# Start-up of the transposed x tiles shared between two engines, PE warm-up transposes, activation-table preloads, and an earlier gate transpose and eviction

A Trainium2 kernel in raw Bass, reviewed for correctness before it was run.

## The reference

~~~python
import numpy as np
import jax, jax.numpy as jnp
from jax import lax
D_MODEL = 1024
BATCH = 1
SEQ = 512
DEPTH = 2
D_MIX = D_MODEL
D_LRU = D_MIX // 2
H_LRU = 8
LRU_BLK = D_LRU // H_LRU
CONV_W = 4
LRU_C = 8.0
D_NSA = D_MIX - D_LRU
HEAD_DIM = 64
N_HEADS = D_NSA // HEAD_DIM
N_KV = 2
GROUP = N_HEADS // N_KV
KV_W = N_KV * HEAD_DIM
CMP_LEN = 32
CMP_STRIDE = 16
CMP_HID = 256
SLC_BLK = 64
SLC_TOPK = 16
WINDOW = 512
WIN_QBLK = 128
SLC_QBLK = 64
ROPE_THETA = 10000.0
EPS = 1e-6
NEG = -1e30
FORCE_BONUS = 1e4
SCALE = HEAD_DIM ** -0.5
D_IN = 2 * D_LRU + 2 * D_NSA + 6 * KV_W + 3 * N_HEADS
kernel_name = 'hymba_griffin_nsa_hybrid'
F32 = jnp.float32
def rmsnorm(x, g):
    xf = x.astype(F32)
    y = xf * lax.rsqrt(jnp.mean(xf * xf, axis=-1, keepdims=True) + EPS)
    return (y * g.astype(F32)).astype(x.dtype)
def rope_tables(seq):
    inv = 1.0 / (ROPE_THETA ** (jnp.arange(0, HEAD_DIM, 2, dtype=F32) / HEAD_DIM))
    ang = jnp.arange(seq, dtype=F32)[:, None] * inv[None, :]
    return jnp.cos(ang), jnp.sin(ang)
def apply_rope(t, cos, sin):
    x1, x2 = jnp.split(t.astype(F32), 2, axis=-1)
    c = cos[None, :, None, :]
    s = sin[None, :, None, :]
    return jnp.concatenate([x1 * c - x2 * s, x2 * c + x1 * s], axis=-1).astype(t.dtype)
def causal_depthwise_conv(u, w, b):
    out = lax.conv_general_dilated(u, w[:, None, :].astype(u.dtype), window_strides=(1,), padding=[(CONV_W - 1, 0)], dimension_numbers=('NWC', 'WIO', 'NWC'), feature_group_count=u.shape[-1])
    return out + b
def rg_lru(u, wa, ba, wi, bi, lam):
    B, S, _ = u.shape
    uf = u.astype(F32)
    uh = uf.reshape(B, S, H_LRU, LRU_BLK)
    r = jax.nn.sigmoid(jnp.einsum('bshi,hij->bshj', uh, wa.astype(F32)).reshape(B, S, D_LRU) + ba.astype(F32))
    i = jax.nn.sigmoid(jnp.einsum('bshi,hij->bshj', uh, wi.astype(F32)).reshape(B, S, D_LRU) + bi.astype(F32))
    log_a = -LRU_C * r * jax.nn.softplus(-lam.astype(F32))
    a = jnp.exp(log_a)
    drive = jnp.sqrt(-jnp.expm1(2.0 * log_a)) * (i * uf)
    def combine(lhs, rhs):
        a1, b1 = lhs
        a2, b2 = rhs
        return a1 * a2, a2 * b1 + b2
    _, h = lax.associative_scan(combine, (a, drive), axis=1)
    return h
def compress(kv, pos, w1, w2):
    B, S, Hk, dh = kv.shape
    n_sub = S // CMP_STRIDE
    ratio = CMP_LEN // CMP_STRIDE
    nc = n_sub - ratio + 1
    sub = kv.reshape(B, n_sub, CMP_STRIDE, Hk, dh)
    blocks = jnp.concatenate([sub[:, r:r + nc] for r in range(ratio)], axis=2)
    blocks = blocks + pos[None, None, :, None, :]
    flat = jnp.moveaxis(blocks, 3, 2).reshape(B, nc, Hk, CMP_LEN * dh)
    return jax.nn.silu(flat @ w1) @ w2
def cmp_attention(q, kc, vc):
    B, S, H, dh = q.shape
    nc = kc.shape[1]
    qg = q.reshape(B, S, N_KV, GROUP, dh)
    s = jnp.einsum('bskgd,bckd->bkgsc', qg, kc, preferred_element_type=F32) * SCALE
    t = jnp.arange(S)
    blk_end = jnp.arange(nc) * CMP_STRIDE + CMP_LEN - 1
    valid = blk_end[None, :] <= t[:, None]
    s = jnp.where(valid, s, NEG)
    p = jnp.where(valid, jax.nn.softmax(s, axis=-1), 0.0)
    o = jnp.einsum('bkgsc,bckd->bskgd', p, vc.astype(F32)).reshape(B, S, H, dh)
    return o, p
def selection_indices(p_cmp, seq):
    nc = p_cmp.shape[-1]
    n_slc = seq // SLC_BLK
    c0 = np.arange(nc)[:, None] * CMP_STRIDE
    j0 = np.arange(n_slc)[None, :] * SLC_BLK
    overlap = np.clip(np.minimum(c0 + CMP_LEN, j0 + SLC_BLK) - np.maximum(c0, j0), 0, None) / CMP_LEN
    m = jnp.asarray(overlap, dtype=F32)
    p_slc = jnp.einsum('bkgsc,cj->bksj', p_cmp, m)
    cur = (jnp.arange(seq) // SLC_BLK)[:, None]
    jj = jnp.arange(n_slc)[None, :]
    forced = (jj == 0) | (jj == cur) | (jj == cur - 1)
    score = jnp.where(forced, p_slc + FORCE_BONUS, p_slc)
    score = jnp.where(jj <= cur, score, NEG)
    k = min(SLC_TOPK, n_slc)
    top_s, idx = lax.top_k(score, k)
    return idx, top_s > NEG / 2
def slc_attention(q, k, v, idx, ok):
    B, S, H, dh = q.shape
    n_slc = S // SLC_BLK
    kk = idx.shape[-1]
    nq = S // SLC_QBLK
    kb = jnp.moveaxis(k.reshape(B, n_slc, SLC_BLK, N_KV, dh), 3, 1)
    vb = jnp.moveaxis(v.reshape(B, n_slc, SLC_BLK, N_KV, dh), 3, 1)
    qc = jnp.moveaxis(q.reshape(B, nq, SLC_QBLK, N_KV, GROUP, dh), 1, 0)
    ic = jnp.moveaxis(idx.reshape(B, N_KV, nq, SLC_QBLK, kk), 2, 0)
    okc = jnp.moveaxis(ok.reshape(B, N_KV, nq, SLC_QBLK, kk), 2, 0)
    tc = jnp.arange(S).reshape(nq, SLC_QBLK)
    gather = jax.vmap(jax.vmap(lambda blocks, ix: blocks[ix]))
    def one_block(args):
        qb, ib, okb, tb = args
        ks = gather(kb, ib)
        vs = gather(vb, ib)
        s = jnp.einsum('bqkgd,bkqnpd->bkgqnp', qb, ks, preferred_element_type=F32) * SCALE
        tok = ib[..., None] * SLC_BLK + jnp.arange(SLC_BLK)
        mask = okb[..., None] & (tok <= tb[None, None, :, None, None])
        s = jnp.where(mask[:, :, None], s, NEG)
        p = jax.nn.softmax(s.reshape(B, N_KV, GROUP, SLC_QBLK, kk * SLC_BLK), axis=-1).reshape(s.shape)
        return jnp.einsum('bkgqnp,bkqnpd->bqkgd', p, vs.astype(F32))
    out = lax.map(one_block, (qc, ic, okc, tc))
    return jnp.moveaxis(out, 0, 1).reshape(B, S, H, dh)
def win_attention(q, k, v):
    B, S, H, dh = q.shape
    nb = S // WIN_QBLK
    nback = WINDOW // WIN_QBLK
    pad = ((0, 0), (WINDOW, 0), (0, 0), (0, 0))
    kp = jnp.pad(k, pad).reshape(B, nb + nback, WIN_QBLK, N_KV, dh)
    vp = jnp.pad(v, pad).reshape(B, nb + nback, WIN_QBLK, N_KV, dh)
    kw = jnp.concatenate([kp[:, j:j + nb] for j in range(nback + 1)], axis=2)
    vw = jnp.concatenate([vp[:, j:j + nb] for j in range(nback + 1)], axis=2)
    qb = q.reshape(B, nb, WIN_QBLK, N_KV, GROUP, dh)
    s = jnp.einsum('bnqkgd,bnpkd->bnkgqp', qb, kw, preferred_element_type=F32) * SCALE
    n_idx = jnp.arange(nb)[:, None]
    tq = n_idx * WIN_QBLK + jnp.arange(WIN_QBLK)[None, :]
    tk = n_idx * WIN_QBLK - WINDOW + jnp.arange((nback + 1) * WIN_QBLK)[None, :]
    diff = tq[:, :, None] - tk[:, None, :]
    mask = (diff >= 0) & (diff < WINDOW) & (tk[:, None, :] >= 0)
    s = jnp.where(mask[None, :, None, None], s, NEG)
    p = jax.nn.softmax(s, axis=-1)
    return jnp.einsum('bnkgqp,bnpkd->bnqkgd', p, vw.astype(F32)).reshape(B, S, H, dh)
def hybrid_layer(x, g, w_in, conv_w, conv_b, wa, ba, wi, bi, lam, pos_k, pos_v, kw1, kw2, vw1, vw2, w_out, cos, sin):
    B, S, _ = x.shape
    h = rmsnorm(x, g)
    z = h @ w_in
    splits = [int(c) for c in np.cumsum([D_LRU, D_LRU, D_NSA, D_NSA, KV_W, KV_W, KV_W, KV_W, KV_W, KV_W])]
    u_lru, g_lru, q, g_nsa, kc, vc, ks, vs, kwn, vwn, gate_logits = jnp.split(z, splits, axis=-1)
    y_lru = rg_lru(causal_depthwise_conv(u_lru, conv_w, conv_b), wa, ba, wi, bi, lam)
    heads = lambda t: t.reshape(B, S, N_KV, HEAD_DIM)
    q = q.reshape(B, S, N_HEADS, HEAD_DIM)
    o_cmp, p_cmp = cmp_attention(q, compress(heads(kc), pos_k, kw1, kw2), compress(heads(vc), pos_v, vw1, vw2))
    idx, ok = selection_indices(p_cmp, S)
    q_rot = apply_rope(q, cos, sin)
    o_slc = slc_attention(q_rot, apply_rope(heads(ks), cos, sin), heads(vs), idx, ok)
    o_win = win_attention(q_rot, apply_rope(heads(kwn), cos, sin), heads(vwn))
    gates = jax.nn.sigmoid(gate_logits.astype(F32)).reshape(B, S, N_HEADS, 3)
    y_nsa = (gates[..., 0:1] * o_cmp + gates[..., 1:2] * o_slc + gates[..., 2:3] * o_win).reshape(B, S, D_NSA)
    y = jnp.concatenate([y_lru * jax.nn.silu(g_lru.astype(F32)), y_nsa * jax.nn.silu(g_nsa.astype(F32))], axis=-1).astype(x.dtype)
    return x + y @ w_out
def setup_inputs(seed: int = 0) -> dict:
    key = jax.random.key(seed)
    ks = jax.random.split(key, 20)
    nrm = lambda k, shape, scale: jax.random.normal(k, shape, dtype=F32) * scale
    u = jax.random.uniform(ks[7], (DEPTH, D_LRU), dtype=F32, minval=0.9, maxval=0.999)
    a0 = u ** (1.0 / LRU_C)
    return {
        'x': nrm(ks[0], (BATCH, SEQ, D_MODEL), 1.0),
        'norm_g': 1.0 + nrm(ks[1], (DEPTH, D_MODEL), 0.02),
        'w_in': nrm(ks[2], (DEPTH, D_MODEL, D_IN), D_MODEL ** -0.5),
        'conv_w': nrm(ks[3], (DEPTH, CONV_W, D_LRU), CONV_W ** -0.5),
        'conv_b': nrm(ks[4], (DEPTH, D_LRU), 0.02),
        'lru_wa': nrm(ks[5], (DEPTH, H_LRU, LRU_BLK, LRU_BLK), LRU_BLK ** -0.5),
        'lru_ba': nrm(ks[6], (DEPTH, D_LRU), 0.02),
        'lru_wi': nrm(ks[8], (DEPTH, H_LRU, LRU_BLK, LRU_BLK), LRU_BLK ** -0.5),
        'lru_bi': nrm(ks[9], (DEPTH, D_LRU), 0.02),
        'lru_lambda': jnp.log(a0) - jnp.log1p(-a0),
        'cmp_pos_k': nrm(ks[10], (DEPTH, CMP_LEN, HEAD_DIM), 0.1),
        'cmp_pos_v': nrm(ks[11], (DEPTH, CMP_LEN, HEAD_DIM), 0.1),
        'cmp_k_w1': nrm(ks[12], (DEPTH, CMP_LEN * HEAD_DIM, CMP_HID), (CMP_LEN * HEAD_DIM) ** -0.5),
        'cmp_k_w2': nrm(ks[13], (DEPTH, CMP_HID, HEAD_DIM), CMP_HID ** -0.5),
        'cmp_v_w1': nrm(ks[14], (DEPTH, CMP_LEN * HEAD_DIM, CMP_HID), (CMP_LEN * HEAD_DIM) ** -0.5),
        'cmp_v_w2': nrm(ks[15], (DEPTH, CMP_HID, HEAD_DIM), CMP_HID ** -0.5),
        'w_out': nrm(ks[16], (DEPTH, D_MIX, D_MODEL), D_MIX ** -0.5),
        'final_g': 1.0 + nrm(ks[17], (D_MODEL,), 0.02),
    }
def reference(x, norm_g, w_in, conv_w, conv_b, lru_wa, lru_ba, lru_wi, lru_bi, lru_lambda, cmp_pos_k, cmp_pos_v, cmp_k_w1, cmp_k_w2, cmp_v_w1, cmp_v_w2, w_out, final_g):
    cos, sin = rope_tables(x.shape[1])
    h = x
    for l in range(DEPTH):
        h = hybrid_layer(h, norm_g[l], w_in[l], conv_w[l], conv_b[l], lru_wa[l], lru_ba[l], lru_wi[l], lru_bi[l], lru_lambda[l], cmp_pos_k[l], cmp_pos_v[l], cmp_k_w1[l], cmp_k_w2[l], cmp_v_w1[l], cmp_v_w2[l], w_out[l], cos, sin)
    return rmsnorm(h, final_g)
_drawn_inputs = setup_inputs
def setup_inputs(seed=0):
    import zlib
    import numpy as np
    out = dict(_drawn_inputs(seed))
    spreads = {}
    factors = {'norm_g': 4.944,
     'lru_ba': 8.0,
     'lru_bi': 8.0,
     'cmp_pos_k': 8.0,
     'cmp_pos_v': 3.366,
     'final_g': 2.875}
    for name, (base, spread) in spreads.items():
        noise = np.random.default_rng([zlib.crc32(name.encode()), seed]).standard_normal(out[name].shape)
        drawn = base * np.exp(spread * noise) if base else spread * noise
        out[name] = __import__('jax').numpy.asarray(drawn.astype(out[name].dtype))
    for name, factor in factors.items():
        out[name] = (out[name] * factor).astype(out[name].dtype)
    return out
~~~

## The kernel before

This version passed the check below.

Parts that the change does not touch are left out, as marked.

~~~python
from contextlib import ExitStack
import numpy as np
import concourse.bass as bass
from concourse import mybir
F32, F32R, BF16 = mybir.dt.float32, mybir.dt.float32r, mybir.dt.bfloat16
ALU, ACT, AX = mybir.AluOpType, mybir.ActivationFunctionType, mybir.AxisListType
P = 128
D_MODEL, SEQ, DEPTH = 1024, 512, 2
D_LRU = D_NSA = 512
LRU_BLK, CONV_W = 64, 4
HD, N_KV, GROUP = 64, 2, 4
CMP_LEN, CMP_STRIDE, CMP_HID = 32, 16, 256
EPS, BIG = 1e-6, 1e30
KT = D_MODEL // P
TT = SEQ // P
CT = D_LRU // P
NC = SEQ // CMP_STRIDE - CMP_LEN // CMP_STRIDE + 1
NPAIR = CMP_LEN // 2
NBLK = N_KV * NC
NCOL = NBLK + 2
HT = CMP_HID // P
COL_U, COL_GL, COL_Q, COL_GN = 0, 512, 1024, 1536
COL_KC, COL_VC, COL_KS, COL_VS, COL_KW, COL_VW, COL_GATE = 2048, 2176, 2304, 2432, 2560, 2688, 2816
N_GATE, GATE_COLS = 24, 32
PG, PFG, PCW, PCB, PBA, PBI, PLAM, NPAR = 0, 16, 24, 56, 64, 72, 80, 88
N_STAGE, N_RING, N_PT, N_E, N_SWP = 4, 3, 3, 6, 2
N_PAIR_COL = 2 * P
FIRST_PIECES = (5, 6)
ROUND_PIECES = ((3,) * 4 + (2,) * 14 + (1,) * 6, (4,) * 4 + (3,) * 12 + (2,) * 8)
SECOND_PIECES, ROUND_AHEAD, TILE_GAP = 2, 2, 12
X_AHEAD = 3
FIRST, SECOND, LAST = "kc", "vc", "vw"
GROUPS = [(0, 0), (0, 1), (0, 2), (1, 2), (1, 0), (1, 1), (2, 0), (2, 2), (2, 1), (3, 2), (3, 0), (3, 1)]
def group_order(i):
    return [group for group in GROUPS if group[0] == i]
def group_end(key):
    if key[0] == "C":
        return (key[1], 2) if key[2] == 1 else None
    return key[1:3] if key[3:] == (1, key[1]) else None
def probs_before(i, b, pair):
    if i == 0:
        return []
    if i == 1 or (i, b) == (2, 0):
# ... lines 44 to 74 left out
def attention(l):
# ... lines 76 to 95 left out
    def put_later(steps):
# ... lines 97 to 107 left out
        while n < len(steps) or any(at >= n for at in due):
# ... lines 109 to 139 left out
            n += 1
            if n >= len(steps) and waiting and not any(at >= n for at in due):
                due[waiting[0][0]] = []
        return out
# ... lines 144 to 176 left out
def schedule():
    s = []
    for l in range(DEPTH):
# ... lines 180 to 189 left out
        if l == 0:
            add(*(("XT", m) for m in range(X_AHEAD)))
            for k in range(KT + 4):
# ... lines 193 to 198 left out
                if k == KT + 1:
                    add(("PAR",))
            add(("Z", "kc"), ("HI",), ("Z", "vc"), ("HI",), ("LO",), ("LO",))
            z("u0", (("RB",),))
            add(("EV", "kc"), ("EV", "vc"), ("FLAT", 0), ("SOFT0",), ("EV", "u0"), ("LO",), ("CONV", 0), ("SOFT1",))
        else:
            z("kc")
            add(("SS",), ("LO",))
            z("vc")
            add(("RB",), ("EV", "kc"), ("EV", "vc"), ("LO",), ("FLAT", 0))
            z("u0")
            add(("EV", "u0"), ("LO",), ("CONV", 0))
        z("u1")
        c1(0, 0, 1)
        add(("EV", "u1"), ("LO",), ("CONV", 1), ("GATES", 0))
        z("ks")
        c1(0, 2, 3)
        add(("C1E", 0), ("EV", "ks"), ("SWAP", "ks"), ("GM", 0), ("LO",), ("GATES", 1), ("C1T", 0), ("SILU1", 0),
            ("SILUT", 0), ("SILU2", 0), ("ROPE", "ks"))
        z("gl0")
        add(("EV", "gl0"), ("RHI", "ks"), ("TANH", "gl0"), ("LO",), ("GM", 1), ("SQRT", 0), ("HID", 0), ("SG", "gl0"),
            ("LOW", "ks"))
        z("kw")
        add(("EV", "kw"), ("SWAP", "kw"), ("HIDE", 0), ("LO",), ("FLAT", 1), ("SCAN", 0), ("YH", 0), ("ROPE", "kw"))
        z("gl1")
        add(("EV", "gl1"), ("RHI", "kw"), ("TANH", "gl1"), ("YL", 0), ("LO",), ("SG", "gl1"), ("LOW", "kw"))
        z("u2")
        c1(1, 0, 1)
        add(("EV", "u2"), ("LO",), ("CONV", 2), ("SCAN", 1), ("YH", 1))
        z("gl2")
        c1(1, 2, 3)
        add(("C1E", 1), ("EV", "gl2"), ("TANH", "gl2"), ("YL", 1), ("LO",), ("GATES", 2), ("C1T", 1), ("SG", "gl2"), ("SILU1", 1),
            ("SILUT", 1))
        z("u3")
        add(("EV", "u3"), ("SILU2", 1), ("LO",), ("GM", 2), ("CONV", 3))
        z("q0", (("HID", 1),))
        add(("EV", "q0"), ("SWAP", "q0"), ("HIDE", 1), ("LO",))
        z("gl3", (("CMP", "q0"), ("GATES", 3)))
        add(("CMPE", "q0"), ("EV", "gl3"), ("TANH", "gl3"), ("ROPE", "q0"), ("RHI", "q0"), ("GM", 3), ("SQRT", 1), ("LO",), ("SG", "gl3"))
        z("q1")
        add(("EV", "q1"), ("SWAP", "q1"), ("SCAN", 2), ("YH", 2), ("LOW", "q0"), ("LO",))
        z("q2", (("CMP", "q1"),))
        add(("CMPE", "q1"), ("EV", "q2"), ("SWAP", "q2"), ("ROPE", "q1"), ("RHI", "q1"), ("YL", 2), ("LO",), ("LOW", "q1"))
        z("q3", (("CMP", "q2"),))
        add(("CMPE", "q2"), ("EV", "q3"), ("SWAP", "q3"), ("ROPE", "q2"), ("RHI", "q2"), ("SCAN", 3), ("YH", 3), ("LO",), ("LOW", "q2"))
        z("gate")
        add(("EV", "gate"), ("LO",))
        z("vs", (("CMP", "q3"),))
        add(("CMPE", "q3"), ("EV", "vs"), ("ROPE", "q3"), ("RHI", "q3"), ("TURN", "gate"), ("TURNE", "gate"), ("YL", 3), ("LOW", "q3"))
        first = score_steps()[0]
        add(("LO",), ("GAFF",))
        z("vw", (("TURN", "vs"), ("TURNE", "vs"), ("S", first), ("MX", first, 0), ("MX", first, 1), ("EX", first, 0), ("EX", first, 1), ("CS1",)))
        add(("EV", "vw"), ("LO",))
        s += attention(l)
        if l + 1 < DEPTH:
            s += [("ON", l, j) for j in range(KT // 2)]
            s.append(("NORM", l))
    for c in range(2):
        s += [("G", l, TT - 1, c, p) for p in range(CT)]
        s.append(("GE", l, TT - 1, c))
    s += [("FMEAN", l, TT - 1), ("FSCALE", l, TT - 1)]
# ... lines 260 to 368 left out
def hybrid_trunk(nc, x, norm_g, w_in, conv_w, conv_b, lru_wa, lru_ba, lru_wi, lru_bi, lru_lambda,
# ... lines 370 to 376 left out
    with ctx:
        def sb(name, shape, dt=F32):
            return ctx.enter_context(nc.sbuf_tensor(name, shape, dt))
        def sem(name):
            return ctx.enter_context(nc.semaphore(name))
        def psum(name, n):
            return [ctx.enter_context(nc.psum_tensor(f"{name}{k}", [P, SEQ], F32)) for k in range(n)]
# ... lines 384 to 394 left out
        cosT, sinT = sb("cosT", [P, SEQ]), sb("sinT", [P, SEQ])
        ident, ones = sb("ident", [P, P]), sb("ones", [P, P])
        ident_b, causal_b = sb("ident_b", [P, 2, P], BF16), sb("causal_b", [P, 2, P], BF16)
        E = sb("E", [P, N_E, SEQ])
# ... lines 399 to 405 left out
        par, posT = sb("par", [P, NPAR]), sb("posT", [P, 2, DEPTH, NPAIR])
        hb, hid = sb("hb", [P, HT, NCOL]), sb("hid", [P, HT, NBLK])
        halves, fold = sb("halves", [P, CMP_HID]), sb("fold", [P, NCOL])
        kc_bd, vc_sb = sb("kc_bd", [P, N_KV * NC]), sb("vc_sb", [NC, N_KV, HD])
        mask_c, row_ok = sb("mask_c", [P, TT, NC]), sb("row_ok", [P, TT])
        gates = sb("gates", [P, TT, N_GATE])
        mn, rs, coef = sb("mn", [P, 2, N_KV, 4]), sb("rs", [P, 2, 2, 8]), sb("coef", [P, 8])
        mnc, rsc = sb("mnc", [P, TT, 8]), sb("rsc", [P, TT, 8])
        soft = sb("soft", [P, 5, 8])
        nsp, psp = sb("nsp", [P, 8]), sb("psp", [P, 8])
        hba, hbi = sb("hba", [P, 8]), sb("hbi", [P, 8])
        ms, mhalf, rt = sb("ms", [P, TT]), sb("mhalf", [P, TT]), sb("rt", [P, TT])
        x_sq = sb("x_sq", [P, TT])
        par_row, pos_row = E[:, 0, 0:P], E[:, 0, P:2 * P]
        flat = cmpb[:, :].rearrange("p (j c) -> p j c", c=NCOL)
        sc = cmpb[:, 0:TT * 8 * NC].rearrange("p (i h c) -> p i h c", i=TT, c=NC)
        fin_sq, fin_ms, fin_rt = sb("fin_sq", [P, TT, 2]), sb("fin_ms", [P, TT]), sb("fin_rt", [P, TT])
        x_tok = probs[:, :, :].rearrange("p (t a) n -> p t (a n)", t=TT)
        dump = [E[:, 2:4, :], E[:, 4:6, :], silu_g[:, 0:2, :], silu_g[:, 2:4, :]]
        sq_tmp, sq_acc, spread_c = swp[:, 0, :], upad[:, CONV_W - 1:], upad[:, CONV_W - 1:]
        diag = probs[:, 0, :]
        UC, A = [probs[:, 0, :], probs[:, 1, :]], [probs[:, 2, :], probs[:, 3, :]]
        M, IU = [probs[:, 4, :], probs[:, 5, :]], [probs[:, 6, :], probs[:, 7, :]]
        THR, THI, TH, SQ = (probsT[:, n, :] for n in range(4))
        wide_c = probsT[:, N_PT, :]
        yn_hi, yn_lo = q_st[:, 0:GROUP, :], q_st[:, GROUP:2 * GROUP, :]
        z_ps, s_ps, t_ps = psum("z_ps", 2), psum("s_ps", 2), psum("t_ps", 2)
        (o_ps,), (a_ps,) = psum("o_ps", 1), psum("a_ps", 1)
        x_banks = [*t_ps, s_ps[0]]
        o_banks, z_banks, aux_banks = [o_ps, a_ps], [*z_ps, o_ps], [a_ps, s_ps[1]]
        x_in = [sem(f"x_in{c}") for c in range(TT)]
        norm_in, par_in, tab_in, small_in = sem("norm_in"), sem("par_in"), sem("tab_in"), sem("small_in")
        x_turned, x_copied, x_squared, x_mean = sem("x_turned"), sem("x_copied"), sem("x_squared"), sem("x_mean")
        staged = [sem(f"staged{k}") for k in range(N_STAGE)]
        stored = sem("stored")
        hi_split, lo_dve, cmp_used = sem("hi_split"), sem("lo_dve"), sem("cmp_used")
        z_full, z_dve = sem("z_full"), sem("z_dve")
        gates_full, gates_read = sem("gates_full"), sem("gates_read")
        a_full, a_dve, a_act = sem("a_full"), sem("a_dve"), sem("a_act")
        s_full, t_full = sem("s_full"), sem("t_full")
        dve_link, pool_link = sem("dve_link"), sem("pool_link")
        first_consts = sem("first_consts")
        consts, lam_ok, exp_lam, lru_par = sem("consts"), sem("lam_ok"), sem("exp_lam"), sem("lru_par")
        x_new, h_hi_ok, h_lo_ok = sem("x_new"), sem("h_hi_ok"), sem("h_lo_ok")
        squared, sq_added, root_ok, diag_ok = sem("squared"), sem("sq_added"), sem("root_ok"), sem("diag_ok")
        gate_tanh, silu_ok = sem("gate_tanh"), sem("silu_ok")
        conv_ok, a_ok, th_ok, sq_ok, m_ok, root_m = sem("conv_ok"), sem("a_ok"), sem("th_ok"), sem("sq_ok"), sem("m_ok"), sem("root_m")
        ylru_ok, ylru_hi, ylru_lo = sem("ylru_ok"), sem("ylru_hi"), sem("ylru_lo")
        flat_ok, flat_act, hid_in, hid_tanh, hid_ok = sem("flat_ok"), sem("flat_act"), sem("hid_in"), sem("hid_tanh"), sem("hid_ok")
        rot_ok, rope_hi, rope_lo, swapped = sem("rot_ok"), sem("rope_hi"), sem("rope_lo"), [sem(f"swapped{k}") for k in range(N_SWP)]
        cs_sub, cs_exp, cs_ok = sem("cs_sub"), sem("cs_exp"), sem("cs_ok")
        min_ok, exp_ok, coef_ok, spread_ok, o_done = sem("min_ok"), sem("exp_ok"), sem("coef_ok"), sem("spread_ok"), sem("o_done")
        pt_act, pt_dve, pv_done = sem("pt_act"), sem("pt_dve"), sem("pv_done")
        ynsa_ok, ynsa_hi, ynsa_lo = sem("ynsa_ok"), sem("ynsa_hi"), sem("ynsa_lo")
        fin_g, fin_squared, fin_read, fin_mean, fin_root = (sem("fin_g"), sem("fin_squared"), sem("fin_read"), sem("fin_mean"),
                                                            sem("fin_root"))
        fin_act, fin_dve = sem("fin_act"), sem("fin_dve")
        z_free, a_free = {"dve": z_dve, "out": x_new, "fin": fin_read}, {"dve": a_dve, "act": a_act}
        N_CONST = 7
        def wait_z(eng, key):
            before = plan.z[z_no[key]][3]
            if before >= 0:
                who, count = plan.freed(plan.z, before)
                eng.wait_ge(z_free[who], count)
        def wait_aux(eng, key):
            before = plan.aux[aux_no[key]][3]
            if before >= 0:
                who, count = plan.freed(plan.aux, before)
                eng.wait_ge(a_free[who], count)
        def z_bank(key):
            return z_banks[plan.z[z_no[key]][2]]
        def aux_bank(key):
# ... lines 478 to 484 left out
        def hi_count(n):
            return sum(key[2] != "gate" for key in plan.split[:n + 1])
        def split_into(n):
            key, slot = plan.split[n], n % N_RING
# ... lines 489 to 493 left out
        def per_layer(things, l):
            return len(things) // DEPTH * l
        def wait_low(eng, n):
            eng.wait_ge(lo_dve, n + 1)
        def prob_cols(i, b):
            return b * (i + 1) * P if i < 2 else 0
        def wait_turned(eng, key):
            d = data_no[key]
            eng.wait_ge(pt_dve if d % 2 else pt_act, d // 2 + 1)
        def wait_turn_bank(eng, n):
            if n >= 2:
                old = plan.turns[n - 2]
                if old[1] == "B":
                    eng.wait_ge(spread_ok, plan.coef_no[(old[0], old[2], old[3])] + 1)
                else:
                    wait_turned(eng, old)
        def o_bank(l, i, b):
            return o_banks[group_no[(l, i, b)] % 2]
        def flat_in(eng, l, kv, g):
            name, c = ("kc", "vc")[kv], 2 * l + kv
            eng.wait_ge(z_dve, plan.freed(plan.z, z_no[("Z", l, name)])[1])
            if c >= 1:
                eng.wait_ge(a_full, aux_no[("C1", (c - 1) // 2, (c - 1) % 2)] + 1)
            if kv == 0 and l >= 1:
                eng.wait_ge(t_full, per_layer(plan.turns, l))
            tokens = e_slot((l, name))[g * HD:(g + 1) * HD, :].rearrange("p (c j h) -> p h j c", j=NPAIR // 2, h=2)
            for h in range(2):
# ... lines 521 to 526 left out
            return ins
        def x_part(eng, c):
            cols = slice(c * 2 * P, (c + 1) * 2 * P)
            eng.dma_start(x_tok[:, :, cols], x[0].rearrange("(t p) n -> p t n", p=P)[:, :, cols]).then_inc(x_in[c], 16)
        def chunk_done(n):
            return z_no[plan.z_keys(plan.split[n])[-1]] + 1
# ... lines 533 to 638 left out
        def _(pool):
# ... lines 640 to 645 left out
            link(pool.affine_select(out=ident[:, :], in_=ident[:, :], compare_op=ALU.not_equal, fill=1.0,
                                    base=0, pattern=[[-1, P]], channel_multiplier=1))
            pool.memset(ones[:, :], 1.0).then_inc(first_consts, 1)
            link(pool.memset(ident_b[:, :, :], 0.0))
            for h in range(2):
# ... lines 651 to 656 left out
            pool.tensor_tensor(pick[:, :], pick[:, :], gate_rows[:, 3, :], ALU.add).then_inc(consts, 1)
            pool.tensor_tensor(fold[:, :], ident[:, 0:NCOL], ident[:, NCOL:2 * NCOL], ALU.add).then_inc(consts, 1)
            link(pool.memset(causal_b[:, :, :], 0.0))
            for h in range(2):
# ... lines 661 to 682 left out
            def root(tag):
                if tag < 0:
                    pool.wait_ge(x_mean, 1)
                else:
                    pool.wait_ge(a_dve, plan.freed(plan.aux, aux_no[("ss", tag)])[1])
# ... lines 688 to 712 left out
        def _(act):
            def split_hi(n):
                key = plan.split[n]
                if key[2] == "gate":
                    return
                act.wait_ge(staged[load_no[key] % N_STAGE], plan.staged_at[key])
                if key[0] == "OT":
                    act.wait_ge(z_full, z_no[("Z", key[1], f"gn{GROUP - 1}")] + 1)
                elif n >= N_RING:
                    act.wait_ge(z_full, chunk_done(n - N_RING))
                act.activation(split_into(n)[0], stage_of(key), ACT.Copy).then_inc(hi_split, 1)
            def norm_tile(tag, m):
                n = tag * KT + m
                if tag + 1 < DEPTH:
                    col = PG + KT + n
                    act.activation(h_hi[:, m, :], xT[:, m, :], ACT.Copy, scale=par[:, col:col + 1]).then_inc(h_hi_ok, 1)
                if n >= 1:
                    act.wait_ge(sq_added, n)
                act.activation(sq_tmp, xT[:, m, :], ACT.Square).then_inc(squared, 1)
            def rstd_in(tag):
                act.wait_ge(a_full, aux_no[("rb", tag)] + 1)
                act.activation(rstd[:, :], aux_bank(("rb", tag))[:, :], ACT.Copy).then_inc(a_act, 1)
            def evicted(l, name):
                act.wait_ge(z_dve, plan.freed(plan.z, z_no[("Z", l, name)])[1])
            act.dma_start(par_row[PG:PG + DEPTH * KT, :], norm_g.rearrange("l (m p) -> (l m) p", p=P)).then_inc(norm_in, 16)
            x_part(act, 1)
            x_part(act, 3)
            act.wait_ge(a_dve, 1)
            for m in range(KT):
                act.wait_ge(x_copied, m + 1)
                act.activation(h_hi[:, m, :], xT[:, m, :], ACT.Copy, scale=par[:, PG + m:PG + m + 1]).then_inc(h_hi_ok, 1)
                if m in (1, 5):
                    split_hi(m // 4)
                if m == 6:
                    for c in range(TT):
                        act.wait_ge(x_in[c], 16)
                if m >= 6:
                    for t in (2 * m - 12, 2 * m - 11):
                        act.activation(dump[t].rearrange("p a n -> p (a n)"), x_tok[:, t, :], ACT.Square,
                                       accum_out=x_sq[:, t:t + 1]).then_inc(x_squared, 1)
            split_hi(2)
            split = N_RING
            for st in sched:
                kind = st[0]
                if kind == "ON":
                    act.wait_ge(x_new, KT * st[1] + 2 * st[2] + 1)
                    norm_tile(st[1], 2 * st[2])
                if kind in ("ON", "HI") and split < len(plan.split):
                    split_hi(split)
                    split += 1
                if kind == "RB":
                    rstd_in(st[1] - 1)
                if kind == "SOFT0":
                    act.wait_ge(lam_ok, 1)
                    act.activation(soft[:, 2, :], soft[:, 1, :], ACT.Exp, scale=-1.0).then_inc(exp_lam, 1)
                if kind == "TANH":
                    _, l, name = st
                    evicted(l, name)
                    act.activation(silu_g[:, int(name[-1]), :], e_slot((l, name)), ACT.Tanh, scale=0.5).then_inc(gate_tanh, 1)
                elif kind == "GATES":
                    _, l, t = st
# ... lines 774 to 776 left out
                    for h in range(2):
                        act.wait_ge(gates_full, 2 * n + h + 1)
                        for ab, (dst, bias) in enumerate(((THR, hba), (THI, hbi))):
                            of = slice((ab ^ h) * LRU_BLK, ((ab ^ h) + 1) * LRU_BLK)
                            act.activation(dst[h * LRU_BLK:(h + 1) * LRU_BLK, :], t_ps[h][of, :], ACT.Tanh, bias=bias[of, n:n + 1],
                                           scale=0.5).then_inc(gates_read, 1)
                    act.wait_ge(gates_read, 4 * n + 4)
                    if n == 0:
                        act.wait_ge(lru_par, 1)
                    act.activation(A[t % 2], THR, ACT.Exp, bias=nsp[:, n:n + 1], scale=nsp[:, n:n + 1]).then_inc(a_ok, 1)
                    act.activation(TH, THR, ACT.Tanh, bias=psp[:, n:n + 1], scale=psp[:, n:n + 1]).then_inc(th_ok, 1)
                    act.wait_ge(a_ok, n + 1)
                    act.activation(SQ, A[t % 2], ACT.Square).then_inc(sq_ok, 1)
                elif kind == "SQRT":
                    _, l, half = st
                    act.wait_ge(m_ok, CT * l + 2 * half + 2)
                    for t in (2 * half, 2 * half + 1):
                        act.activation(M[t % 2], M[t % 2], ACT.Sqrt, scale=0.25).then_inc(root_m, 1)
                elif kind == "YH" and st[2] == "n":
                    _, l, _, i = st
                    act.wait_ge(ynsa_ok, TT * l + i + 1)
                    act.activation(yn_hi[:, :, i * P:(i + 1) * P],
                                   e_slot((l, f"y{i}")).rearrange("p (r q) -> p r q", r=GROUP),
                                   ACT.Copy).then_inc(ynsa_hi, 1)
                elif kind == "YH":
                    _, l, t = st
                    act.wait_ge(ylru_ok, CT * l + t + 1)
                    if l >= 1 and t == 0:
                        act.wait_ge(z_full, z_no[("OL", l - 1, KT - 1)] + 1)
                    act.activation(y_hi[:, t, :], UC[t % 2], ACT.Copy).then_inc(ylru_hi, 1)
                elif kind == "FLAT":
                    _, l, kv = st
                    flat_in(act, l, kv, 0).then_inc(flat_act, 1)
                elif kind == "C1E":
                    key = ("C1", *st[1:])
                    act.wait_ge(a_full, aux_no[key] + 1)
                    act.activation(halves[:, :], aux_bank(key)[:, 0:CMP_HID], ACT.Copy).then_inc(a_act, 1)
                elif kind == "SILUT":
                    c = 2 * st[1] + st[2]
                    act.wait_ge(hid_in, c + 1)
                    act.activation(hid[:, :, :], hb[:, :, 0:NBLK], ACT.Tanh, scale=0.5).then_inc(hid_tanh, 1)
                elif kind == "RHI":
                    _, l, name = st
                    act.wait_ge(rot_ok, rope_no[(l, name)] + 1)
# ... lines 821 to 828 left out
                elif kind == "TURNE":
                    _, l, name = st
                    act.wait_ge(a_full, aux_no[("TURN", l, name)] + 1)
                    if l >= 1:
                        act.wait_ge(pv_done, per_layer(plan.data, l))
                    if name == "gate":
                        act.activation(gates[:, :, :], a_ps[:, 0:TT * N_GATE].rearrange("p (t n) -> p t n", t=TT),
                                       ACT.Tanh, scale=0.5).then_inc(a_act, 1)
                    else:
                        act.activation(v_sb[:, 0 if name == "vs" else 1, :, :],
                                       a_ps[:, :].rearrange("p (t n) -> p t n", t=TT), ACT.Copy).then_inc(a_act, 1)
                elif kind == "CS1":
                    act.wait_ge(cs_sub, st[1] + 1)
                    act.activation(sc[:, :, :, :], sc[:, :, :, :], ACT.Exp, scale=-1.0).then_inc(cs_exp, 1)
                elif kind == "EX":
# ... lines 844 to 855 left out
                    for at, g in exp_parts(step, half):
# ... lines 857 to 859 left out
                        act.activation(probs[:, 4 * pair + 2 * g + r, c0:c0 + W], s_ps[g][:, at * W:(at + 1) * W], ACT.Exp, scale=-1.0,
                                       bias=mn[:, m % 2, g, at:at + 1], accum_out=rs[:, i % 2, b, col:col + 1]).then_inc(exp_ok, 1)
                elif kind == "T":
                    key = (st[1], *st[2])
                    if key[1] != "B" and data_no[key] % 2 == 0:
                        n, d, rows = turn_no[key], data_no[key], P if key[1] == "P" else NC
                        act.wait_ge(t_full, n + 1)
                        if d >= N_PT:
                            act.wait_ge(pv_done, d - N_PT + 1)
                        act.activation(probsT[0:rows, d % N_PT, :], t_ps[n % 2][0:rows, :], ACT.Copy).then_inc(pt_act, 1)
                    elif key[1] == "B":
                        l, _, i, b = key
# ... lines 872 to 876 left out
                        else:
                            act.wait_ge(o_done, group_no[(l, i - 1, 1)] + 1)
                        act.activation(spread_c, t_ps[turn_no[key] % 2][:, :], ACT.Copy).then_inc(spread_ok, 1)
                elif kind == "ON":
                    act.wait_ge(x_new, KT * st[1] + 2 * st[2] + 2)
                    norm_tile(st[1], 2 * st[2] + 1)
                elif kind == "GE":
                    _, l, t, c = st
                    act.wait_ge(z_full, z_no[("G", l, t, c)] + 1)
                    act.activation(swp[:, c, :], z_bank(("G", l, t, c))[:, :], ACT.Square, scale=D_MODEL ** -0.5,
                                   accum_out=fin_sq[:, t, c:c + 1]).then_inc(fin_squared, 1)
                elif kind == "FSCALE":
                    t = st[2]
                    act.wait_ge(fin_root, t + 1)
                    act.wait_ge(fin_read, 2 * t + 1)
                    act.activation(fin_half(t, 0), fin_half(t, 0), ACT.Copy, scale=fin_rt[:, t:t + 1]).then_inc(fin_act, 1)
        @block.vector
        def _(dve):
            links = [0]
            def link(ins):
                links[0] += 1
                ins.then_inc(dve_link, 1)
                dve.wait_ge(dve_link, links[0])
            def h_low(tag, m):
                n = (tag + 1) * KT + m
                dve.wait_ge(h_hi_ok, n + 1)
                dve.scalar_tensor_tensor(out=h_lo[:, m, :], in0=xT[:, m, :], scalar=par[:, PG + n:PG + n + 1],
                                         in1=h_hi[:, m, :].bitcast(F32), op0=ALU.mult, op1=ALU.subtract).then_inc(h_lo_ok, 1)
            def split_lo(n):
                key = plan.split[n]
                if key[2] == "gate":
                    dve.wait_ge(staged[load_no[key] % N_STAGE], plan.staged_at[key])
                    if key[1] >= 1:
                        dve.wait_ge(z_full, z_no[("Z", key[1] - 1, "gate")] + 1)
                    scale = par[:, PG + KT * key[1]:PG + KT * (key[1] + 1)].rearrange("p (k a) -> p k a", a=1)
                    dve.tensor_tensor(gate_w[:, :, :], gate_part(key), scale.to_broadcast([P, KT, GATE_COLS]),
# ... lines 913 to 925 left out
            def wait_e(key):
# ... lines 927 to 935 left out
                elif name in ("vs", "vw", "gate"):
                    dve.wait_ge(a_full, aux_no[("TURN", l, name)] + 1)
                elif stem(name) in ("gl", "gn"):
                    dve.wait_ge(silu_ok, plan.silus[(l, name)] + 1)
# ... lines 940 to 967 left out
            def softplus():
# ... lines 969 to 978 left out
                link(dve.tensor_scalar(LG, LG, 0.0, None, ALU.max))
                link(dve.scalar_tensor_tensor(out=LG, in0=RC, scalar=2.0, in1=LG, op0=ALU.mult, op1=ALU.add))
                dve.tensor_scalar(nsp[:, :], LG, -4.0, None, ALU.mult)
                link(dve.tensor_scalar(psp[:, :], LG, 4.0, None, ALU.mult))
                dve.tensor_copy(soft[:, 1, :], psp[:, :]).then_inc(lru_par, 1)
            def x_copy(m):
                dve.wait_ge(x_turned, m + 1)
                dve.tensor_copy(xT[:, m, :], x_banks[m % X_AHEAD][:, :]).then_inc(x_copied, 1)
            dve.wait_ge(a_full, aux_no["norm"] + 1)
            dve.tensor_copy(par[:, 0:DEPTH * KT], aux_bank("norm")[:, 0:DEPTH * KT]).then_inc(a_dve, 1)
            dve.wait_ge(a_dve, 1)
            x_copy(0)
            x_copy(1)
            x_copy(2)
            split_lo(0)
            h_low(-1, 0)
            for m in range(3, KT):
                h_low(-1, m - 2)
                x_copy(m)
                if m == 6:
                    split_lo(1)
            h_low(-1, KT - 2)
            h_low(-1, KT - 1)
            dve.wait_ge(x_squared, TT)
            dve.tensor_scalar(ms[:, :], x_sq[:, :], 1.0 / D_MODEL, EPS, ALU.mult, ALU.add).then_inc(x_mean, 1)
            split_lo(2)
            diagonal(-1)
            dve.wait_ge(a_full, aux_no["params"] + 1)
            dve.tensor_copy(par[:, DEPTH * KT:NPAR], aux_bank("params")[:, DEPTH * KT:NPAR]).then_inc(a_dve, 1)
            dve.wait_ge(a_full, aux_no["pos"] + 1)
            dve.tensor_copy(posT[:, :, :, :], aux_bank("pos")[:, 0:2 * DEPTH * NPAIR]
                            .rearrange("p (v l j) -> p v l j", v=2, l=DEPTH)).then_inc(a_dve, 1)
            split = N_RING
            sc3 = sc[:, :, :, :].rearrange("p i h c -> p (i h) c")
            def spread(v):
                return v[:, :, :].rearrange("p i (h a) -> p (i h) a", a=1).to_broadcast([P, TT * 8, NC])
            for st in sched:
                kind = st[0]
                if kind == "ON":
                    _, l, j = st
                    for m in (2 * j, 2 * j + 1):
                        key = ("ON", l, m)
                        dve.wait_ge(z_full, z_no[key] + 1)
                        dve.wait_ge(z_dve, plan.freed(plan.z, z_no[("OL", l, m)])[1])
                        dve.tensor_tensor(xT[:, m, :], xT[:, m, :], z_bank(key)[:, :], ALU.add).then_inc(x_new, 1)
                        if l + 1 < DEPTH and m % 2 == 0:
                            h_low(l, m)
                if kind == "EV":
                    projected(("Z", *st[1:]))
                if kind in ("ON", "LO") and split < len(plan.split):
# ... lines 1029 to 1144 left out
                elif kind == "GAFF":
                    dve.wait_ge(a_act, plan.freed(plan.aux, aux_no[("TURN", st[1], "gate")])[1])
                    link(dve.tensor_scalar(gates[:, :, :], gates[:, :, :], 1.0, 0.5, ALU.add, ALU.mult))
                elif kind == "CS1":
                    l = st[1]
                    dve.wait_ge(a_dve, plan.freed(plan.aux, aux_no[("CMP", l, "q3")])[1])
                    link(dve.tensor_reduce(mnc[:, :, :], sc[:, :, :, :], AX.X, ALU.min))
                    dve.tensor_tensor(sc3, sc3, spread(mnc), ALU.subtract).then_inc(cs_sub, 1)
# ... lines 1153 to 1222 left out
                elif kind == "OLE":
                    key = ("OL", *st[1:])
                    dve.wait_ge(z_full, z_no[key] + 1)
                    dve.tensor_tensor(xT[:, st[2], :], xT[:, st[2], :], z_bank(key)[:, :], ALU.add).then_inc(z_dve, 1)
                elif kind == "NORM":
                    mean_square(st[1])
# ... lines 1229 to 1247 left out
        def _(pe):
# ... lines 1249 to 1312 left out
            def spread_rstd(tag):
                wait_aux(pe, ("rb", tag))
                pe.wait_ge(diag_ok, tag + 2)
                pe.matmul(aux_bank(("rb", tag))[:, :], ones[:, :], diag, start=True, stop=True).then_inc(a_full, 1)
            def scores(l, step):
                i, branches, heads = step
# ... lines 1319 to 1321 left out
                if m == per_layer(plan.steps, l):
                    pe.wait_ge(consts, N_CONST)
                    pe.wait_ge(a_dve, plan.freed(plan.aux, aux_no[("CMP", l, "q3")])[1])
                    pe.wait_ge(rope_hi, rope_no[(l, "q3")] + 1)
                    pe.wait_ge(rope_lo, rope_no[(l, "q3")] + 1)
                many, wide = len(parts(step)), len(branches) * W
                for at, (pair, r) in enumerate(heads):
# ... lines 1329 to 1366 left out
            def weigh(key):
# ... lines 1368 to 1379 left out
                if first and group - per_layer(plan.groups, l) < 2:
                    pe.wait_ge(z_dve, plan.freed(plan.z, z_no[("Z", l, LAST)])[1])
                    pe.wait_ge(a_act, plan.freed(plan.aux, aux_no[("TURN", l, LAST)])[1])
                for g in range(N_KV):
                    if b < 2:
                        v, rows = v_sb[:, b, k, g * HD:(g + 1) * HD], P
                    else:
                        v, rows = vc_sb[:, g, :], NC
                    ins = pe.matmul(o_bank(l, i, b)[g * HD:(g + 1) * HD, pair * N_PAIR_COL:(pair + 1) * N_PAIR_COL], v,
                                    probsT[0:rows, d % N_PT, g * 2 * P:(g + 1) * 2 * P],
                                    start=first, stop=last, skip_group_check=True)
                ins.then_inc(pv_done, 1)
            def turn_x(m):
                if m % 2 == 0:
                    pe.wait_ge(x_in[m // 2], 16)
                if m >= X_AHEAD:
                    pe.wait_ge(x_copied, m - X_AHEAD + 1)
                for t in range(TT):
                    ins = pe.transpose(x_banks[m % X_AHEAD][:, t * P:(t + 1) * P], x_tok[:, t, m * P:(m + 1) * P], ident[:, :])
                ins.then_inc(x_turned, 1)
            def turn_params():
                pe.wait_ge(par_in, 16 * 9)
                pe.transpose(aux_bank("params")[:, 0:NPAR], par_row[0:NPAR, :], ident[0:NPAR, 0:NPAR]).then_inc(a_full, 1)
                wait_aux(pe, "pos")
                n_pos = 2 * DEPTH * NPAIR
                pe.transpose(aux_bank("pos")[:, 0:n_pos], pos_row[0:n_pos, :], ident[0:n_pos, 0:n_pos]).then_inc(a_full, 1)
            n_norm = DEPTH * KT
            pe.wait_ge(first_consts, 1)
            pe.wait_ge(norm_in, 16)
            pe.transpose(aux_bank("norm")[:, 0:n_norm], par_row[0:n_norm, :], ident[0:n_norm, 0:n_norm]).then_inc(a_full, 1)
            for st in sched:
                kind = st[0]
                if kind == "ZP" and st[2] == "gate":
                    gate_chunk(("Z", *st[1:3]))
                elif kind == "ZP":
                    for k in range(*st[3:]):
                        z_piece(("Z", *st[1:3]), k)
                elif kind == "ON":
                    if st[2] == 0:
                        pe.wait_ge(ynsa_lo, TT * (st[1] + 1))
                    for k in range(KT):
# ... lines 1421 to 1512 left out
_INS = ["x", "norm_g", "w_in", "conv_w", "conv_b", "lru_wa", "lru_ba", "lru_wi", "lru_bi", "lru_lambda",
# ... lines 1514 to 1519 left out
def kernel(**inputs):
# ... lines 1521 to 1525 left out
    for name, a in [*named, *zip(("rope_cos", "rope_sin"), rope_tables())]:
        arrays[f"in_{name}"] = a
        args.append(nc.dram_tensor(f"in_{name}", a.shape, mybir.dt.from_np(a.dtype), kind="ExternalInput").ap())
    args.append(nc.dram_tensor("out", (1, SEQ, D_MODEL), F32, kind="ExternalOutput").ap())
# ... lines 1530 to 1532 left out
~~~

## The change

The change shortens the start of the kernel and some ScalarE stalls. Three of the eight transposed x tiles are now copied out of PSUM by ScalarE instead of VectorE, with a helper `wait_x` choosing the right semaphore, and the first splits and the squares of x are reordered around that. The PE runs 20 throwaway transposes while it waits for the first DMA, and tiny activations load the needed activation table ahead of use. The gate's transpose and its tanh now come before the last compressed-score eviction, so ScalarE does them before rounding the rotated q3.

~~~diff
--- before.py
+++ after.py
@@ -27,9 +27,9 @@
 N_PAIR_COL = 2 * P
 FIRST_PIECES = (5, 6)
 ROUND_PIECES = ((3,) * 4 + (2,) * 14 + (1,) * 6, (4,) * 4 + (3,) * 12 + (2,) * 8)
 SECOND_PIECES, ROUND_AHEAD, TILE_GAP = 2, 2, 12
-X_AHEAD = 3
+X_AHEAD, X_ON_ACT, N_WARM = 3, (3, 5, 7), 20
 FIRST, SECOND, LAST = "kc", "vc", "vw"
 GROUPS = [(0, 0), (0, 1), (0, 2), (1, 2), (1, 0), (1, 1), (2, 0), (2, 2), (2, 1), (3, 2), (3, 0), (3, 1)]
 def group_order(i):
     return [group for group in GROUPS if group[0] == i]
@@ -218,9 +218,9 @@
         z("gl0")
         add(("EV", "gl0"), ("RHI", "ks"), ("TANH", "gl0"), ("LO",), ("GM", 1), ("SQRT", 0), ("HID", 0), ("SG", "gl0"),
             ("LOW", "ks"))
         z("kw")
-        add(("EV", "kw"), ("SWAP", "kw"), ("HIDE", 0), ("LO",), ("FLAT", 1), ("SCAN", 0), ("YH", 0), ("ROPE", "kw"))
+        add(("EV", "kw"), ("SWAP", "kw"), ("HIDE", 0), ("LO",), ("FLAT", 1), ("TABLE",), ("SCAN", 0), ("YH", 0), ("ROPE", "kw"))
         z("gl1")
         add(("EV", "gl1"), ("RHI", "kw"), ("TANH", "gl1"), ("YL", 0), ("LO",), ("SG", "gl1"), ("LOW", "kw"))
         z("u2")
         c1(1, 0, 1)
@@ -241,11 +241,11 @@
         add(("CMPE", "q1"), ("EV", "q2"), ("SWAP", "q2"), ("ROPE", "q1"), ("RHI", "q1"), ("YL", 2), ("LO",), ("LOW", "q1"))
         z("q3", (("CMP", "q2"),))
         add(("CMPE", "q2"), ("EV", "q3"), ("SWAP", "q3"), ("ROPE", "q2"), ("RHI", "q2"), ("SCAN", 3), ("YH", 3), ("LO",), ("LOW", "q2"))
         z("gate")
-        add(("EV", "gate"), ("LO",))
+        add(("EV", "gate"), ("LO",), ("TABLE",))
         z("vs", (("CMP", "q3"),))
-        add(("CMPE", "q3"), ("EV", "vs"), ("ROPE", "q3"), ("RHI", "q3"), ("TURN", "gate"), ("TURNE", "gate"), ("YL", 3), ("LOW", "q3"))
+        add(("TURN", "gate"), ("TURNE", "gate"), ("CMPE", "q3"), ("EV", "vs"), ("ROPE", "q3"), ("RHI", "q3"), ("YL", 3), ("LOW", "q3"))
         first = score_steps()[0]
         add(("LO",), ("GAFF",))
         z("vw", (("TURN", "vs"), ("TURNE", "vs"), ("S", first), ("MX", first, 0), ("MX", first, 1), ("EX", first, 0), ("EX", first, 1), ("CS1",)))
         add(("EV", "vw"), ("LO",))
@@ -414,9 +414,9 @@
         soft = sb("soft", [P, 5, 8])
         nsp, psp = sb("nsp", [P, 8]), sb("psp", [P, 8])
         hba, hbi = sb("hba", [P, 8]), sb("hbi", [P, 8])
         ms, mhalf, rt = sb("ms", [P, TT]), sb("mhalf", [P, TT]), sb("rt", [P, TT])
-        x_sq = sb("x_sq", [P, TT])
+        x_sq, table = sb("x_sq", [P, TT]), sb("table", [P, 1])
         par_row, pos_row = E[:, 0, 0:P], E[:, 0, P:2 * P]
         flat = cmpb[:, :].rearrange("p (j c) -> p j c", c=NCOL)
         sc = cmpb[:, 0:TT * 8 * NC].rearrange("p (i h c) -> p i h c", i=TT, c=NC)
         fin_sq, fin_ms, fin_rt = sb("fin_sq", [P, TT, 2]), sb("fin_ms", [P, TT]), sb("fin_rt", [P, TT])
@@ -434,9 +434,9 @@
         x_banks = [*t_ps, s_ps[0]]
         o_banks, z_banks, aux_banks = [o_ps, a_ps], [*z_ps, o_ps], [a_ps, s_ps[1]]
         x_in = [sem(f"x_in{c}") for c in range(TT)]
         norm_in, par_in, tab_in, small_in = sem("norm_in"), sem("par_in"), sem("tab_in"), sem("small_in")
-        x_turned, x_copied, x_squared, x_mean = sem("x_turned"), sem("x_copied"), sem("x_squared"), sem("x_mean")
+        x_turned, x_copied, x_copied_act, x_squared, x_mean = sem("x_turned"), sem("x_copied"), sem("x_copied_act"), sem("x_squared"), sem("x_mean")
         staged = [sem(f"staged{k}") for k in range(N_STAGE)]
         stored = sem("stored")
         hi_split, lo_dve, cmp_used = sem("hi_split"), sem("lo_dve"), sem("cmp_used")
         z_full, z_dve = sem("z_full"), sem("z_dve")
@@ -461,8 +461,14 @@
                                                             sem("fin_root"))
         fin_act, fin_dve = sem("fin_act"), sem("fin_dve")
         z_free, a_free = {"dve": z_dve, "out": x_new, "fin": fin_read}, {"dve": a_dve, "act": a_act}
         N_CONST = 7
+        def wait_x(eng, m):
+            on_act = sum(k in X_ON_ACT for k in range(m + 1))
+            if m in X_ON_ACT:
+                eng.wait_ge(x_copied_act, on_act)
+            else:
+                eng.wait_ge(x_copied, m + 1 - on_act)
         def wait_z(eng, key):
             before = plan.z[z_no[key]][3]
             if before >= 0:
                 who, count = plan.freed(plan.z, before)
@@ -736,22 +742,29 @@
                 act.wait_ge(z_dve, plan.freed(plan.z, z_no[("Z", l, name)])[1])
             act.dma_start(par_row[PG:PG + DEPTH * KT, :], norm_g.rearrange("l (m p) -> (l m) p", p=P)).then_inc(norm_in, 16)
             x_part(act, 1)
             x_part(act, 3)
+            act.wait_ge(first_consts, 1)
+            act.activation(table[:, :], ones[:, 0:1], ACT.Copy)
             act.wait_ge(a_dve, 1)
+            def x_squares(t):
+                act.activation(dump[t].rearrange("p a n -> p (a n)"), x_tok[:, t, :], ACT.Square,
+                               accum_out=x_sq[:, t:t + 1]).then_inc(x_squared, 1)
             for m in range(KT):
-                act.wait_ge(x_copied, m + 1)
+                if m in X_ON_ACT:
+                    act.wait_ge(x_turned, m + 1)
+                    act.activation(xT[:, m, :], x_banks[m % X_AHEAD][:, :], ACT.Copy).then_inc(x_copied_act, 1)
+                wait_x(act, m)
                 act.activation(h_hi[:, m, :], xT[:, m, :], ACT.Copy, scale=par[:, PG + m:PG + m + 1]).then_inc(h_hi_ok, 1)
-                if m in (1, 5):
+                if m in (1, 4):
                     split_hi(m // 4)
-                if m == 6:
-                    for c in range(TT):
-                        act.wait_ge(x_in[c], 16)
-                if m >= 6:
-                    for t in (2 * m - 12, 2 * m - 11):
-                        act.activation(dump[t].rearrange("p a n -> p (a n)"), x_tok[:, t, :], ACT.Square,
-                                       accum_out=x_sq[:, t:t + 1]).then_inc(x_squared, 1)
+            for c in range(TT):
+                act.wait_ge(x_in[c], 16)
+            x_squares(0)
+            x_squares(1)
             split_hi(2)
+            x_squares(2)
+            x_squares(3)
             split = N_RING
             for st in sched:
                 kind = st[0]
                 if kind == "ON":
@@ -791,8 +804,10 @@
                     _, l, half = st
                     act.wait_ge(m_ok, CT * l + 2 * half + 2)
                     for t in (2 * half, 2 * half + 1):
                         act.activation(M[t % 2], M[t % 2], ACT.Sqrt, scale=0.25).then_inc(root_m, 1)
+                elif kind == "TABLE":
+                    act.activation(table[:, :], nsp[:, 0:1], ACT.Tanh)
                 elif kind == "YH" and st[2] == "n":
                     _, l, _, i = st
                     act.wait_ge(ynsa_ok, TT * l + i + 1)
                     act.activation(yn_hi[:, :, i * P:(i + 1) * P],
@@ -987,22 +1002,18 @@
             dve.wait_ge(a_full, aux_no["norm"] + 1)
             dve.tensor_copy(par[:, 0:DEPTH * KT], aux_bank("norm")[:, 0:DEPTH * KT]).then_inc(a_dve, 1)
             dve.wait_ge(a_dve, 1)
             x_copy(0)
-            x_copy(1)
-            x_copy(2)
-            split_lo(0)
-            h_low(-1, 0)
-            for m in range(3, KT):
-                h_low(-1, m - 2)
-                x_copy(m)
-                if m == 6:
-                    split_lo(1)
-            h_low(-1, KT - 2)
+            for m in range(1, KT):
+                if m not in X_ON_ACT:
+                    x_copy(m)
+                h_low(-1, m - 1)
+                if m in (1, 5):
+                    split_lo(m // 4)
             h_low(-1, KT - 1)
+            split_lo(2)
             dve.wait_ge(x_squared, TT)
             dve.tensor_scalar(ms[:, :], x_sq[:, :], 1.0 / D_MODEL, EPS, ALU.mult, ALU.add).then_inc(x_mean, 1)
-            split_lo(2)
             diagonal(-1)
             dve.wait_ge(a_full, aux_no["params"] + 1)
             dve.tensor_copy(par[:, DEPTH * KT:NPAR], aux_bank("params")[:, DEPTH * KT:NPAR]).then_inc(a_dve, 1)
             dve.wait_ge(a_full, aux_no["pos"] + 1)
@@ -1392,9 +1403,9 @@
             def turn_x(m):
                 if m % 2 == 0:
                     pe.wait_ge(x_in[m // 2], 16)
                 if m >= X_AHEAD:
-                    pe.wait_ge(x_copied, m - X_AHEAD + 1)
+                    wait_x(pe, m - X_AHEAD)
                 for t in range(TT):
                     ins = pe.transpose(x_banks[m % X_AHEAD][:, t * P:(t + 1) * P], x_tok[:, t, m * P:(m + 1) * P], ident[:, :])
                 ins.then_inc(x_turned, 1)
             def turn_params():
@@ -1404,8 +1415,10 @@
                 n_pos = 2 * DEPTH * NPAIR
                 pe.transpose(aux_bank("pos")[:, 0:n_pos], pos_row[0:n_pos, :], ident[0:n_pos, 0:n_pos]).then_inc(a_full, 1)
             n_norm = DEPTH * KT
             pe.wait_ge(first_consts, 1)
+            for _ in range(N_WARM):
+                pe.transpose(o_ps[:, 0:P], ident[:, :], ident[:, :])
             pe.wait_ge(norm_in, 16)
             pe.transpose(aux_bank("norm")[:, 0:n_norm], par_row[0:n_norm, :], ident[0:n_norm, 0:n_norm]).then_inc(a_full, 1)
             for st in sched:
                 kind = st[0]
~~~

## The check

The check is the build for the chip, then a run in the instruction-level simulator with its race detector on. The run must end, and the outputs must be finite and agree with the reference within bounds. The ways it can end:

A. it passes
B. a data race: two accesses to the same memory (SBUF, PSUM or DRAM) that nothing orders, a PSUM bank conflict among them
C. a semaphore race: a wait that different increments can meet, or an increment or clear that is not ordered with a wait and can change what the wait sees
D. deadlock or hang: instructions wait on each other for ever, whether the build finds the cycle, the simulator stops, or the run times out
E. NaN or inf turns up in an output or on the way
F. wrong values: finite, but they differ from the reference by more than the check allows
G. a read of memory that was never written or still holds another tile's data, or an access out of bounds
H. the build refuses the kernel: no space, an operand or instruction that the hardware rules do not allow, or a check of the builder such as low-precision accumulation
I. the chip stops the program with an error

## The review, before the run

**x copies and semaphore counts.** `x_copied` now rises only for m = 0, 1, 2, 4, 6 (five times), and `x_copied_act` for 3, 5, 7. `wait_x` gives:
- m = 0, 1, 2: `x_copied` ≥ 1, 2, 3.
- m = 4: 5−1 = 4. m = 6: 7−2 = 5.
- m = 3, 5, 7: `x_copied_act` ≥ 1, 2, 3.

Each count is reached exactly by the copy meant. Each semaphore has one incrementing engine. A leftover wait for eight on `x_copied` would hang, but none is in the code shown.

**PSUM banks of the transposes.** Tile m uses bank m % 3. `turn_x(6)` overwrites tile 3's bank and waits for ScalarE's first copy. `turn_x(7)` waits for `x_copied` ≥ 4, which is tile 4. Tiles 3, 4 and 5 wait for 0, 1 and 2. Later users of `t_ps` and `s_ps[0]` follow the projections, which need all eight `h_hi`, and `h_hi(7)` follows the last copy.

**xT.** ScalarE's read after its own write is held by `wait_x(act, m)`. VectorE's `h_low` waits on `h_hi_ok`, which is behind ScalarE's copy.

**Cycles at start-up.** `h_low(m-1)` still follows `x_copy(m)`, which needs only a transpose issued up to three tiles ahead. `split_lo(1)` at m = 5 needs `split_hi(1)`, now after `h_hi(4)`, which needs `x_copy(4)` from the trip before. `x_copy(6)` comes later. `split_lo(2)` needs `split_hi(2)`, which waits for staged data and not for `x_mean`. `m // 4` gives 0 and 1 for both (1, 4) and (1, 5). No loop closes.

**x_tok and the dumps.** `diag` overwrites `probs[:, 0, :]`, part of `x_tok`. VectorE no longer waits for `x_turned` 8 itself, but `h_low(-1, 7)` waits for `h_hi_ok` 8, behind ScalarE's wait for that transpose. It also waits for all four `x_squared`. The four dump areas are distinct, and later writers follow that wait.

**Warm-up.** `ident` is complete before `first_consts`, since its `affine_select` is linked ahead of the `ones` memset. `o_ps` next serves as the third projection bank, written by the same PE with a fresh group. Nothing reads the warm-up values. The 20 writes overlap on one engine without a wait. The Trainium skill's TensorE page says matmuls start and complete in program order.

**TABLE.** `table` is never read. Its writes repeat on ScalarE without their own semaphore, but between any two of them ScalarE passes `act.wait_ge(gates_read, 4 * n + 4)` on its own later increments, so the earlier write has finished. `nsp` is ready: GATES 0 precedes the first TABLE and waits for `lru_par`. The step's form matches `("PAR",)` and `("CS1",)`, and only ScalarE handles it.

**Gate move.** PE still runs CMP q3 and then TURN gate, so `a_full` numbers and banks stay. VectorE's own order is unchanged too. Only ScalarE swaps TURNE gate with RHI q3. TURN gate needs the gate eviction and a free `a_ps`; any earlier occupant is freed by VectorE's CMPE, which needs no TURNE. For layer 1, overwriting `gates` is behind the layer's own gate eviction on VectorE, after layer 0's readers. GAFF still waits for `a_act`.

**Numerics and space.** A ScalarE Copy of fp32 to fp32 changes no values that matter. `table` adds 4 bytes of data per partition, and there is one more semaphore.

**Least trusted place:** the split of `x_copied`, where VectorE lost direct waits and relies on transitive order through `h_hi_ok`. Next come the unsynchronised warm-up writes to `o_ps`. Both hold as traced.

Chances: A 88%, B 4%, C 1%, D 3%, E 1%, F 1%, G 1%, H 1%, I 0%.

Forecast: A

## The result

The version passed the check. It also gave the right result on a Trainium2 chip.

## Which parts matter

Each of these was run through the same check:

- the change without its part at lines 1396 to 1408 (from `pe.wait_ge(x_copied, m - X_AHEAD + 1)`) of the kernel before: failed with a data race ("PsumBankConflict: PSUM bank conflict (core 0): PE WRITE(t_ps0) and the earlier Activation READ(t_ps0) both use PSUM bank 4, partitions 0-31, and nothing orders them: the earlier instruction is Activation instruction #9 and engine PE is only synchronized with Activation instructions through #8. Two engines may not access one 2048-byte PSUM bank within the same 32-partition quadrant at the same time, reads included and whether or not their bytes overlap (here partitions 0-127 on Activation and 0-127 on PE): the bank is one single-ported RAM per partition a")

## Why

**The x banks, the part that a run decides.** Tile m is transposed into `x_banks[m % X_AHEAD]`, so t_ps0 takes tiles 0, 3 and 6. Tile 3 is in `X_ON_ACT = (3, 5, 7)`, so ScalarE reads it there. Before `turn_x(6)` may write that bank, `wait_x(pe, m - X_AHEAD)` waits for `x_copied_act` ≥ 1, which is that copy. For m = 7 the helper gives `x_copied` ≥ 4, the copy of tile 4 out of t_ps1.

With the old `pe.wait_ge(x_copied, m - X_AHEAD + 1)`, m = 6 waits for `x_copied` ≥ 4. VectorE now copies only 0, 1, 2, 4 and 6, so the fourth increment is tile 4, not tile 3. Nothing then orders PE's write of t_ps0 against ScalarE's read.

The run without lines 1396 to 1408 failed just so: "PE WRITE(t_ps0) and the earlier Activation READ(t_ps0) both use PSUM bank 4", with PE synchronized only "through #8". At start-up ScalarE reads t_ps0 for tile 3 alone. Counted from one without waits, its instructions are three DMA starts, the table load, `h_hi` 0 and 1, `split_hi(0)`, `h_hi` 2 (#8) and the copy of tile 3 (#9), assuming that chunk 0 is not a gate chunk. PE reaches #8 because VectorE's `x_copy(4)` follows `h_low(-1, 2)`, which waits for `h_hi` 2. That run also dropped the warm-up transposes, but the message is about the wait.

**ScalarE's own wait.** In the trip m = 4, ScalarE waits through `wait_x` for `x_copied` ≥ 4. Had `act.wait_ge(x_copied, m + 1)` stayed, it would wait there for the fifth increment. That is VectorE's `x_copy(6)`, which stands after `h_low(-1, 4)` in VectorE's code, and `h_low(-1, 4)` waits for ScalarE's `h_hi` 4, which stands after the wait. That would be a cycle (not run).

**xT.** For tiles 3, 5 and 7 ScalarE writes `xT` and reads it back behind `wait_x(act, m)`. VectorE's `h_low` reads it behind `dve.wait_ge(h_hi_ok, n + 1)`, which follows that copy.

**x_tok and its reuse as diag.** `diag` lies on `probs[:, 0, :]`, inside `x_tok`. VectorE builds it after `dve.wait_ge(x_squared, TT)`, so all four squares have read `x_tok`. It also comes after `h_low(-1, KT - 1)`, which stands behind ScalarE's wait for the eighth `x_turned`. The body of `diagonal` is among the lines left out, so what else it waits for is not shown.

**Reordered splits.** `split_lo(1)` stands after `h_low(-1, 4)` on VectorE, and `split_hi(1)` stands after `h_hi` 4 on ScalarE. `split_lo(2)` stands before the wait on `x_squared`, and `split_hi(2)` needs staged weights only. No wait shown points back.

**Warm-up and TABLE.** The warm-up reads `ident` after `first_consts`, and PE itself next uses `o_ps` as a projection bank. `table` is never read. Each pair of writes to it has a wait on ScalarE's own `gates_read` between them.

**Gate move.** Only ScalarE's order changes in the steps shown. `GAFF` still waits for the `a_act` count of the gate transpose.

**Not settled.** The warm-up, the TABLE steps, the gate move and the new order of squares were not left out one by one. The plan code that assigns aux banks is among the lines left out. No timing is shown, so whether the change saves time is open.

## On a chip

The version gave the right result on a Trainium2 chip, so nothing about its numbers is left open for that run. The Trainium skill's PSUM page says that colliding readers can get wrong data, near the edge of the overlap even without an error, so the order of the bank accesses rests on the waits and the race detector more than on one good run. Whether the warm-up and the early table loads help is a matter of timing, and nothing shown measures it.

## The review in hindsight

The forecast of A was right. The step that decided it was counting each semaphore by the tile it stands for, and then the line "`turn_x(6)` overwrites tile 3's bank and waits for ScalarE's first copy". The run with the old wait failed on that pair of accesses in t_ps0. The review also named the split of `x_copied` as the place of least trust, which is where the one shown failure lies, although it gave VectorE's lost waits as the reason and not PE's reuse of the banks.

Two small flaws remain. "`h_low(m-1)` still follows `x_copy(m)`" is true only for the tiles VectorE copies; for m = 3, 5 and 7 VectorE has no copy in that trip. The conclusion still holds, because in that trip `h_low` needs `h_hi` m - 1, which stands on ScalarE before the copy of tile m. And "`a_full` numbers and banks stay" was put as settled by PE's order, while the plan code that picks the banks is left out; the pass shows that banks and waits fit together, not that they are unchanged.

## What to carry to other kernels

When some of a loop's copies move to another engine, the old semaphore no longer counts tiles. Recompute every wait on it, the producer's wait before it reuses a PSUM bank included, and name which trip each increment stands for. A wait whose number can still be reached need not hang: here the old one was met by a later tile's copy and left a bank conflict. Order against one engine's later instruction must be traced, through waits or drains, at least as far as the instruction that uses the bank (a later compute instruction of that engine serves too), not only to the one before it.
